# A change to a kernel

A Trainium2 kernel in Tile. Each change is traced through the code before it is run; then its result is given, and at the end why.

## The inputs

From the reference program:

~~~python
D_MODEL = 1024
BATCH = 1
SEQ = 512
DEPTH = 2
DEC_BATCH = 8
DEC_SEQ = 4
PAST_LEN = 256
PAGE_SIZE = 128
HEAD_DIM = 64
N_HEADS = D_MODEL // 128
N_KV_HEADS = max(2, N_HEADS // 4)
Q_PER_KV = N_HEADS // N_KV_HEADS
ATT_WIDTH = N_HEADS * HEAD_DIM
KV_WIDTH = N_KV_HEADS * HEAD_DIM
N_KV_STREAMS = 6
N_CACHED_STREAMS = 4
CMP_LEN = 32
CMP_STRIDE = 16
CMP_HIDDEN = 2 * HEAD_DIM
SEL_BLOCK = 64
SEL_TOPK = 16
N_LOCAL_BLOCKS = 2
WINDOW = 512
Q_BLOCK = 128
FORCED_SCORE = 1e4
POOL_WINDOWS = (2, 4, 8, 16)
N_POOL_GROUPS = 4
POOL_WIDTH = D_MODEL // 4
POOL_GROUP = POOL_WIDTH // N_POOL_GROUPS
POOL_MAX = 16
CONV_WIDTH = 3
CONV_DIM = D_MODEL // 4
D_FF = ((8 * D_MODEL // 3 + 127) // 128) * 128
ROPE_THETA = 10000.0
EPS = 1e-6
IN_SPLITS = (POOL_WIDTH, ATT_WIDTH, N_KV_STREAMS * KV_WIDTH, 3 * N_HEADS, CONV_DIM, CONV_DIM, CONV_DIM, D_MODEL, D_MODEL, D_MODEL)
IN_WIDTH = sum(IN_SPLITS)
kernel_name = 'nsa_pool_conv_hybrid_step'
~~~

The reference program's inputs, by name, type and shape:

~~~text
x_prompt: float32 [1, 512, 1024]
x_sample: float32 [8, 4, 1024]
cache_kv: float32 [2, 20, 128, 4, 2, 64]
cache_win: float32 [2, 8, 256, 2, 2, 64]
state_pool: float32 [2, 8, 15, 256]
state_conv: float32 [2, 8, 2, 256]
state_ffn: float32 [2, 8, 2, 2816]
page_table: int32 [8, 2]
norm_mix: float32 [2, 1024]
w_in: float32 [2, 1024, 5400]
pool_w: float32 [2, 4, 64, 64]
pool_scale: float32 [2, 256]
cmp_pe: float32 [2, 2, 32, 64]
cmp_w1: float32 [2, 2, 2048, 128]
cmp_w2: float32 [2, 2, 128, 64]
conv_w: float32 [2, 3, 256]
w_br_pool: float32 [2, 256, 1024]
w_br_nsa: float32 [2, 512, 1024]
w_br_conv: float32 [2, 256, 1024]
w_out: float32 [2, 1024, 1024]
norm_ffn: float32 [2, 1024]
ffn_up: float32 [2, 1024, 5632]
ffn_conv: float32 [2, 3, 2816]
ffn_down: float32 [2, 2816, 1024]
norm_final: float32 [1024]
~~~

## The kernel

This version passes the check below. Parts that the changes do not touch are left out, as marked.

~~~python
import numpy as np
import concourse.bass as bass
import concourse.tile as tile
from concourse import mybir
F32 = mybir.dt.float32
F32R = mybir.dt.float32r
I32 = mybir.dt.int32
AF = mybir.ActivationFunctionType
OP = mybir.AluOpType
AX = mybir.AxisListType
LABEL = None
L = 2
D = 1024
KT = 8
NP = 512
NS = 8
ND = 4
NT = NP + NS * ND
HF = NT // 2
PAST = 256
DFF = 2816
FT = DFF // 128
NPG = 20
NEG = -1.0e30
EXT = 2 + NP + NS * 6
CBW = NS * 128 + 256 + 16
NBLK = NS * 16 + 32 + 1
CHUNKS = ((0, 4), (4, 8), (8, 12), (12, 16), (16, 19), (19, 22))
O_POOL, O_Q, O_KV, O_NG = 0, 256, 768, 1536
O_CB, O_CC, O_CX = 1560, 1816, 2072
O_GP, O_GN, O_GC = 2328, 3352, 4376
POOLW = (2, 4, 8, 16)
def _cols(spec):
    off, out = 0, {}
    for name, n in spec:
        out[name] = (off, off + n)
        off += n
    return out, off
NM, NM_W = _cols([("g_mix", 16), ("g_ffn", 16), ("g_fin", 8)])
S1, S1_W = _cols([("pscale", 2), ("convw", 6), ("pe", 64), ("st_conv", 32), ("st_pool", 240)])
S2, S2_W = _cols([("ffnw", 66), ("st_ffn", 352)])
CS, CS_W = _cols([("ident", 128), ("causal", 128), ("mcmp", 128), ("gsel", 8), ("invc", 32)])
C1, C1_W = _cols([("cosc", NBLK), ("sinc", NBLK)])
C2, C2_W = _cols([("mext", 128), ("pick", 256)])
Z_TILES = ([O_KV + 0, O_KV + 128, O_KV + 256, O_KV + 512]
# ... lines 46 to 49 left out
def _consts():
    out = [np.zeros((128, w), np.float32) for w in (CS_W, C1_W, C2_W)]
    def put(name, a):
        for c, cols in zip(out, (CS, C1, C2)):
            if name in cols:
                s, e = cols[name]
                c[:a.shape[0], s:e] = a.reshape(a.shape[0], -1)
# ... lines 57 to 60 left out
    pos = np.concatenate([np.arange(NP), np.tile(PAST + np.arange(ND), NS)]).astype(np.float32)
    ang = (pos[None, :] * iv[:, None]).astype(np.float32).astype(np.float64)
    rope = np.stack([np.cos(ang), np.sin(ang) * sg]).astype(np.float32)
    pc = np.concatenate([np.tile(16 * np.arange(16) + 31, NS), 16 * np.arange(32) + 31, [0]]).astype(np.float32)
# ... lines 65 to 79 left out
    pk = np.zeros((32, 2, 128), np.float32)
# ... lines 81 to 90 left out
def pack(inp):
    f = {k: np.asarray(v) for k, v in inp.items()}
    A = np.ascontiguousarray
# ... lines 94 to 100 left out
    def put(l, name, a):
        d, cols = (s1, S1) if name in S1 else (s2, S2)
        s, e = cols[name]
        d[l, :, s:e] = a.reshape(128, e - s)
    def fm(v):
        return v.reshape(-1, 128).T
# ... lines 107 to 109 left out
    for l in range(L):
# ... lines 111 to 117 left out
        put(l, "st_ffn", f["state_ffn"][l].reshape(NS, 2, FT, 128).transpose(3, 2, 0, 1))
    out["norms"], out["sm1"], out["sm2"] = nm, s1, s2
    out["pt"] = A(f["page_table"].reshape(1, 16))
    c = f["cache_kv"]
# ... lines 122 to 132 left out
    for t in Z_TILES:
        if isinstance(t, tuple):
            b = O_Q + t[1] * 64
            m = np.concatenate([wi[:, :, b:b + 64], wi[:, :, b + 256:b + 320]], axis=2)
        else:
            m = wi[:, :, t:t + 128]
        tiles.append(m.reshape(L, KT, 128, 128).transpose(0, 2, 1, 3))
    out["w_in"] = A(np.stack(tiles, axis=1))
    out["w_ng"] = A(wi[:, :, O_NG:O_NG + 24].reshape(L, KT, 128, 24).transpose(0, 2, 1, 3))
    def mt(a):
        k, n = a.shape[1] // 128, a.shape[2] // 128
        return a.reshape(L, k, 128, n, 128).transpose(0, 3, 2, 1, 4)
# ... lines 145 to 148 left out
    out["up"] = A(mt(f["ffn_up"]))
    out["down"] = A(mt(f["ffn_down"]))
    pw = np.zeros((L, 128, 2, 128), np.float32)
    for g in range(4):
# ... lines 153 to 162 left out
OUTS = {
    "yT": (128, KT, NT), "kvT": (L, 4, 128, NT), "wT": (L, 2, 128, NT), "wcK": (L, 128, NS * PAST),
    "wcV": (L, 128, NS * 256), "poP": (L, 2, 128, 15), "poS": (L, 2, 128, NS * 15),
    "co": (L, 128, 2, 18), "fo": (L, 128, FT, 18),
}
def unpack(r):
    y = r["yT"].transpose(2, 1, 0).reshape(NT, D)
    y_p = y[:NP].reshape(1, NP, D)
    y_s = y[NP:].reshape(NS, ND, D)
    kv = r["kvT"].transpose(0, 3, 1, 2).reshape(L, NT, 4, 2, 64)
    kv_p = kv[:, :NP].reshape(L, 1, NP, 4, 2, 64)
    kv_s = kv[:, NP:].reshape(L, NS, ND, 4, 2, 64)
    wn = r["wT"].transpose(0, 3, 1, 2).reshape(L, NT, 2, 2, 64)
    win_p = wn[:, :NP].reshape(L, 1, NP, 2, 2, 64)
    kc = r["wcK"].reshape(L, 2, 64, NS, PAST).transpose(0, 3, 4, 1, 2)
    vc = r["wcV"].reshape(L, 128, NS, 2, 128).transpose(0, 2, 3, 1, 4).reshape(L, NS, PAST, 2, 64)
    win_s = np.concatenate([np.stack([kc, vc], axis=3), wn[:, NP:].reshape(L, NS, ND, 2, 2, 64)], axis=2)
    po_p = r["poP"].transpose(0, 3, 1, 2).reshape(L, 1, 15, 256)
    po_s = r["poS"].reshape(L, 2, 128, NS, 15).transpose(0, 3, 4, 1, 2).reshape(L, NS, 15, 256)
    def st(a, n):
        a = a.transpose(0, 3, 2, 1).reshape(L, 18, n)
        return a[:, :2].reshape(L, 1, 2, n), a[:, 2:].reshape(L, NS, 2, n)
    co_p, co_s = st(r["co"], 256)
    fo_p, fo_s = st(r["fo"], DFF)
    C = np.ascontiguousarray
    return tuple(C(a) for a in (y_p, y_s, kv_p, kv_s, win_p, win_s, po_p, po_s, co_p, co_s, fo_p, fo_s))
class Task:
    def __init__(self, name, evac, w, x, m, pre, mode, stage):
        self.name, self.evac, self.w, self.x, self.m = name, evac, w, x, m
        self.pre, self.mode, self.stage = pre, mode, stage
class Trunk:
    def __init__(self, tc, ins, outs, ctx, slots=47, work=9, fill=1.6, look=3, lag=3, pk=(0, 4), np_=4, nps=2, pm=7):
        self.tc, self.nc, self.i, self.o = tc, tc.nc, ins, outs
        pool = lambda name, **k: ctx.enter_context(tc.tile_pool(name=name, **k))
        self.cp = pool("cp", bufs=1)
        self.wp = pool("wp", bufs=4)
        self.bp = pool("bp", bufs=3)
        self.tp = pool("tp", bufs=slots)
        self.kp = pool("kp", bufs=work)
        self.dp = pool("dp", bufs=1, space=bass.MemoryType.DRAM)
        self.sp = pool("sp", bufs=2)
        self.ps = pool("ps", bufs=1, space=bass.MemoryType.PSUM)
        self.n = 0
        self.pk, self.np_, self.nps, self.pm = pk, np_, nps, pm
        self.fill, self.look, self.lag = fill, look, lag
    def nm(self, p):
        self.n += 1
        return f"{p}{self.n}"
    def T(self, w=NT, dt=F32):
        return self.tp.tile([128, w], dt, tag="T", name=self.nm("t"))
    def W(self, w=NT, dt=F32, tag="W", bufs=None):
        return self.kp.tile([128, w], dt, tag=tag, bufs=bufs, name=self.nm(tag))
    def B(self, w=2592, dt=F32):
        return self.bp.tile([128, w], dt, tag="B", name=self.nm("b"))
    def S(self, w, tag, dt=F32):
        return self.sp.tile([128, w], dt, tag=tag, bufs=1 if w >= 90 and tag not in ("cm", "pg") else 2, name=self.nm(tag))
    def psum(self, tag, bufs):
        return self.ps.tile([128, 512], F32, tag=tag, bufs=bufs, name=self.nm("p" + tag))
    def G(self):
        return self.psum("g", 3)
    def PS(self):
        return self.psum("s", self.nps)
    def PT(self):
        return self.psum("t", 4 - self.nps)
    def PO(self):
        return self.psum("o", 1)
    def c(self, name):
        for t, cols in ((self.cst, CS), (self.cst1, C1), (self.cst2, C2)):
            if name in cols:
                s, e = cols[name]
                return t[:, s:e]
    def sm(self, name):
        t, cols = (self.sm1, S1) if name in S1 else (self.sm2, S2)
        s, e = cols[name]
        return t[:, s:e]
    def load(self, ap, n, m=128):
        raw = self.wp.tile([128, 8, 128], F32, tag="raw", bufs=2, name=self.nm("wr"))
        r = raw.rearrange("p a b -> p (a b)")[:, :n * m].rearrange("p (a b) -> p a b", b=m)
        self.nc.sync.dma_start(r, ap)
        return r
    def weights(self, ap, n, m=128, whole=False, fill=False):
# ... lines 244 to 248 left out
        for k0 in range(0, n, 4):
            k1 = min(n, k0 + 4)
            hi = self.wp.tile([128, 4, 128], F32R, tag="hi", name=self.nm("wh"))
            lo = self.wp.tile([128, 4, 128], F32R, tag="lo", name=self.nm("wl"))
            h = hi.rearrange("p a b -> p (a b)")[:, :(k1 - k0) * m].rearrange("p (a b) -> p a b", b=m)
            w = lo.rearrange("p a b -> p (a b)")[:, :(k1 - k0) * m].rearrange("p (a b) -> p a b", b=m)
            nc.scalar.copy(h, r[:, k0:k1])
            (nc.gpsimd if fill and k0 in self.pk else nc.vector).tensor_sub(w, r[:, k0:k1], h)
            out += [(h[:, k], w[:, k]) for k in range(k1 - k0)]
        return out
    def mm3(self, p, w, x, cs, m, a, b):
        (wh, wl), (xh, xl) = w, x
        self.nc.tensor.matmul(p[:m, :HF], wh, xh[:, cs], start=a, stop=False)
        self.nc.tensor.matmul(p[:m, :HF], wh, xl[:, cs], start=False, stop=False)
        self.nc.tensor.matmul(p[:m, :HF], wl, xh[:, cs], start=False, stop=b)
    def half(self, p, hf, w, x, m):
        cs = slice(hf * HF, hf * HF + HF)
        for k in range(len(w)):
            self.mm3(p, w[k], x[k], cs, m, k == 0, k == len(w) - 1)
            yield 0.354
    def halves(self, ps, fn, m=128):
        for hf in range(2):
            fn(ps[hf][:m, :HF], slice(hf * HF, hf * HF + HF))
    def split(self, src, scale=None, w=NT):
        hi, lo = self.T(w, F32R), self.T(w, F32R)
        if scale is None:
            self.nc.scalar.copy(hi, src)
            self.nc.vector.tensor_sub(lo, src, hi)
        else:
            self.nc.scalar.activation(hi, src, AF.Copy, scale=scale)
            self.nc.vector.scalar_tensor_tensor(lo, src, scale, hi, op0=OP.mult, op1=OP.subtract)
        return hi, lo
    def square_sum(self, x, k, by, add):
        nc = self.nc
        q = self.T() if k == 0 or add is None else self.W()
        if by is nc.scalar:
            nc.scalar.square(q, x)
        else:
            by.tensor_mul(q, x, x)
        if k == 0:
            self.acc, self.side = q, None
        elif add is None:
            self.side = q
        else:
            a = self.side if add is nc.gpsimd and self.side is not None else self.acc
            add.tensor_add(a, a, q)
        if k == KT - 1 and self.side is not None:
            nc.vector.tensor_add(self.acc, self.acc, self.side)
    def rstd_sum(self):
        LABEL and LABEL("rsum")
        nc = self.nc
        p = self.PO()
        for j in range(5):
            t0 = 128 * j if j < 4 else NT - 128
            nc.tensor.matmul(p[:, j:j + 1], self.acc[:, t0:t0 + 128], self.ones[:, 0:1], start=True, stop=True)
        v, y, t = self.S(5, "nv"), self.S(5, "ny"), self.S(5, "nt")
        it = self.S(5, "ni", I32)
        nc.vector.tensor_scalar(v, p[:, 0:5], 1.0 / D, 1e-6, op0=OP.mult, op1=OP.add)
        nc.vector.tensor_scalar(it, v.bitcast(I32), 1, None, op0=OP.logical_shift_right)
        nc.vector.tensor_scalar(y.bitcast(I32), it, -1.0, float(0x5f3759df), op0=OP.mult, op1=OP.add)
        for _ in range(3):
            nc.vector.scalar_tensor_tensor(t, y, -0.5, y, op0=OP.mult, op1=OP.mult)
            nc.vector.tensor_mul(t, t, v)
            nc.vector.scalar_tensor_tensor(y, t, 1.5, y, op0=OP.add, op1=OP.mult)
        self.ry = y
    def rstd_rows(self):
        LABEL and LABEL("rrow")
        nc = self.nc
        out, y = self.T(), self.ry
        p1, p2 = self.PO(), self.PT()
        for j in range(4):
            nc.tensor.transpose(p1[:, 128 * j:128 * j + 128], y[:, j:j + 1].to_broadcast([128, 128]), self.ident)
        nc.tensor.transpose(p2[:, 0:128], y[:, 4:5].to_broadcast([128, 128]), self.ident)
        nc.scalar.copy(out[:, 0:NP], p1)
        nc.scalar.copy(out[:, NP:NT], p2[:, 96:128])
        self.r = out
    def setup(self):
        nc, i = self.nc, self.i
        self.cst = self.cp.tile([128, CS_W], F32, name="cst")
        self.norms = self.cp.tile([128, NM_W], F32, name="norms")
        self.ones = self.cp.tile([128, 2], F32, name="ones")
        self.ptt = self.cp.tile([1, 16], I32, name="ptt")
        self.cst1 = self.cst2 = None
        nc.sync.dma_start(self.norms, i["norms"])
        nc.vector.memset(self.ones, 1.0)
        self.x = [self.T() for _ in range(KT)]
        for k in range(KT):
            nc.sync.dma_start(self.x[k], i["xT"][:, k])
            if k == 1:
                self.ahead(1)
        self.ahead(2)
        nc.sync.dma_start(self.cst, i["cst"])
        nc.sync.dma_start(self.ptt, i["pt"])
        self.ident = self.c("ident")
    def page(self, j):
        return self.nc.sync.value_load(self.ptt[0:1, j:j + 1], min_val=0, max_val=NPG - 1)
    def pages_cmp(self, l):
        nc = self.nc
        cb = [self.B(), self.B()]
        self.cb = [b.rearrange("p (g w) -> p g w", g=2) for b in cb]
    def pages_some(self, l, js):
        nc = self.nc
        for j in js:
            v = self.page(j)
            for st in range(2):
                nc.sync.dma_start(self.cb[st][:, :, 64 * j:64 * j + 64],
                                  self.i["pgA"][l, bass.ds(v, 1), :, st].rearrange("o p g n -> p (o g) n"))
    def sample_kv(self, l, G):
        nc, i, o = self.nc, self.i, self.o
        s, w = self.B(2048), self.B(2048)
        for n in range(8):
            v = self.page(8 * G + n)
            for b, a in ((0, "pgK"), (1024, "pgV")):
                nc.sync.dma_start(s[:, b + 128 * n:b + 128 * n + 128], i[a][l, bass.ds(v, 1)].rearrange("o p n -> p (o n)"))
        g = slice(1024 * G, 1024 * G + 1024)
        for b, a, c in ((0, "winK", "wcK"), (1024, "winV", "wcV")):
            nc.sync.dma_start(w[:, b:b + 1024], i[a][l, :, g])
            nc.sync.dma_start(o[c][l, :, g], w[:, b:b + 1024])
        return s, w
    def z_raw(self, ps):
        z = self.W()
        self.halves(ps, lambda p, cs: self.nc.vector.tensor_mul(z[:, cs], p, self.r[:, cs]))
        return z
    def z_rope(self, ps):
        nc = self.nc
        z, s, t = self.W(), self.W(), self.T()
        self.halves(ps, lambda p, cs: nc.scalar.copy(z[:, cs], p))
        for a, b in ((0, 32), (32, 0), (64, 96), (96, 64)):
            nc.sync.dma_start(s[a:a + 32], z[b:b + 32])
        nc.vector.tensor_mul(t, z, self.cosr)
        nc.gpsimd.tensor_mul(s, s, self.sinr)
        nc.vector.tensor_add(t, t, s)
        return t
    def k_stack(self, kr, off):
        nc = self.nc
        out = []
        for g in range(2):
            a, b = slice(64 * g, 64 * g + 64), slice(64 - 64 * g, 128 - 64 * g)
            k = self.T(off + NP, F32R)
            nc.scalar.copy(k[a, off:], kr[a, 0:NP])
            nc.vector.tensor_sub(k[b, off:], kr[a, 0:NP], k[a, off:])
            out.append(k)
        return out
    def v_stack(self, z):
        LABEL and LABEL("vst")
        nc = self.nc
        p = self.PT()
        for b in range(4):
            nc.tensor.transpose(p[:, 128 * b:128 * b + 128], z[:, 128 * b:128 * b + 128], self.ident)
        p = p.rearrange("p (b g d) -> p b g d", b=4, g=2)
        out = []
        for g in range(2):
            v = self.T(512, F32R).rearrange("p (b n) -> p b n", b=4)
            nc.scalar.copy(v[:, :, 0:64], p[:, :, g])
            nc.vector.tensor_sub(v[:, :, 64:128], p[:, :, g], v[:, :, 0:64])
            out.append(v)
        return out
    def cmp_prompt(self, st, z):
        nc = self.nc
        cb = self.cb[st]
        for g in range(2):
            for par in range(2):
                nc.gpsimd.tensor_copy(cb[64 * par:64 * par + 64, g, NS * 128:NS * 128 + 256],
                                      z[64 * g:64 * g + 64, par:NP:2])
        pe = self.sm("pe").rearrange("p (s g c) -> p s g c", s=2, g=2)
        nc.gpsimd.tensor_copy(cb[:, :, NS * 128 + 256:], pe[:, st])
    def compress(self, st, w):
        LABEL and LABEL("cmp")
        p = self.PS()
        cb = self.cb[st]
        for c in range(16):
            self.nc.tensor.matmul(p[:, :2 * NBLK], w[:, c], cb[:, :, c:c + 8 * (NBLK - 1) + 1:8],
                                  start=c == 0, stop=c == 15)
        return p
    def gelu(self, p):
# ... lines 424 to 426 left out
        W = 2 * NBLK
# ... lines 428 to 432 left out
        nc.scalar.activation(t, u, AF.Tanh, scale=0.7978845608028654)
        nc.vector.scalar_tensor_tensor(u, t, 1.0, h, op0=OP.add, op1=OP.mult)
        return u
    def cmp_k(self, hid):
        LABEL and LABEL("cmpk")
        nc = self.nc
        W = 2 * NBLK
        p1, p2 = self.PS(), self.PS()
# ... lines 441 to 476 left out
    def seq6(a, m0, m1):
        return a[:, 2 + NP:EXT].rearrange("p (s t) -> p s t", s=NS)[:, :, m0:m1]
    @staticmethod
    def seq4(a):
        return a[:, NP:NT].rearrange("p (s t) -> p s t", s=NS)
    def ext_conv(self, e, w):
        nc = self.nc
        y = self.W(EXT)
        n = EXT - 2
        nc.scalar.activation(y[:, 0:n], e[:, 0:n], AF.Copy, scale=w[:, 0:1])
        nc.vector.scalar_tensor_tensor(y[:, 0:n], e[:, 1:n + 1], w[:, 1:2], y[:, 0:n], op0=OP.mult, op1=OP.add)
        nc.vector.scalar_tensor_tensor(y[:, 0:n], e[:, 2:n + 2], w[:, 2:3], y[:, 0:n], op0=OP.mult, op1=OP.add)
        return y
    def ext_prefix(self, e, st):
        nc = self.nc
        nc.gpsimd.memset(e[:, 0:2], 0.0)
        nc.gpsimd.tensor_copy(self.seq6(e, 0, 2), st.rearrange("p (s t) -> p s t", s=NS))
    def ext_last(self, e, o):
        nc = self.nc
        nc.gpsimd.tensor_copy(o[:, 0:2], e[:, NP:NP + 2])
        nc.gpsimd.tensor_copy(o[:, 2:18].rearrange("p (s t) -> p s t", s=NS), self.seq6(e, 4, 6))
    def conv_mix(self, j, zc, zx, zb):
        nc, l = self.nc, self.l
        e = self.W(EXT)
        self.ext_prefix(e, self.sm("st_conv")[:, 16 * j:16 * j + 16])
        nc.gpsimd.tensor_mul(e[:, 2:2 + NP], zc[:, 0:NP], zx[:, 0:NP])
        nc.gpsimd.tensor_mul(self.seq6(e, 2, 6), self.seq4(zc), self.seq4(zx))
        self.ext_last(e, self.coO[:, j])
        y = self.ext_conv(e, self.sm("convw")[:, 3 * j:3 * j + 3])
        o = self.W()
        nc.gpsimd.tensor_mul(o[:, 0:NP], y[:, 0:NP], zb[:, 0:NP])
        nc.gpsimd.tensor_mul(self.seq4(o), self.seq6(y, 0, 4), self.seq4(zb))
        return self.split(o)
    def pool_mix(self, j, ps):
# ... lines 511 to 526 left out
        for step in range(2 if j == 0 else 4):
# ... lines 528 to 535 left out
            if h >= 0:
                P = slice(64 * h, 64 * h + 64)
                W = POOLW[2 * j + h]
# ... lines 539 to 546 left out
    def pool_map(self, j, pd):
        LABEL and LABEL("pmap")
        nc = self.nc
        hi, lo = self.T(NT, F32R), self.T(NT, F32R)
        sc = self.sm("pscale")[:, j:j + 1]
        for hf in range(2):
            cs = slice(hf * HF, hf * HF + HF)
            p = self.PS()
            nc.tensor.matmul(p[:, :HF], self.pw[:, j], pd[:, cs], start=True, stop=True)
            nc.scalar.activation(hi[:, cs], p[:, :HF], AF.Copy, scale=sc)
            nc.vector.scalar_tensor_tensor(lo[:, cs], p[:, :HF], sc, hi[:, cs], op0=OP.mult, op1=OP.subtract)
        self.yp[j] = (hi, lo)
    def nsa_gates(self, ps):
        nc = self.nc
        z = self.W()
        self.halves(ps, lambda p, cs: nc.vector.tensor_mul(z[0:24, cs], p, self.r[0:24, cs]), 24)
        nc.scalar.activation(z[0:24], z[0:24], AF.Tanh, scale=0.5)
        nc.vector.tensor_scalar(z[0:24], z[0:24], 0.5, 0.5, op0=OP.mult, op1=OP.add)
        return z
    def nsa_rows(self, z):
        LABEL and LABEL("nrow")
        nc = self.nc
        p = self.PT()
        for i in range(4):
            nc.tensor.transpose(p[:, 24 * i:24 * i + 24], z[0:24, 128 * i:128 * i + 128], self.ident[0:24, 0:24])
        nc.tensor.transpose(p[0:32, 96:120], z[0:24, NP:NT], self.ident[0:24, 0:24])
        self.gate = self.S(96, "gate").rearrange("p (i b h) -> p i b h", i=4, b=3)
        nc.vector.tensor_copy(self.gate, p[:, 0:96].rearrange("p (i b h) -> p i b h", i=4, b=3))
        gt = self.S(24, "gt")
        nc.vector.tensor_copy(gt[0:32], p[0:32, 96:120])
        self.gt32 = gt
    def nsa_sample(self):
        LABEL and LABEL("nsmp")
        nc, gt = self.nc, self.gt32
        p = self.PT()
        for G in range(2):
            nc.tensor.matmul(p[:, 24 * G:24 * G + 24], self.c("pick")[0:32, 128 * G:128 * G + 128], gt[0:32],
                             start=True, stop=True)
        t = self.S(48, "gq").rearrange("p (a h) -> p a h", h=8)
        nc.vector.tensor_mul(t, p[:, 0:48].rearrange("p (a h) -> p a h", h=8),
                             self.c("gsel")[:, None, :].to_broadcast([128, 6, 8]))
        self.gs = self.S(6, "gs")
        nc.vector.reduce_sum(self.gs, t, axis=AX.X)
    def sample_prep(self):
        LABEL and LABEL("smpp")
        nc = self.nc
        q = self.T(256)
        self.qbd = q.rearrange("p (s g r t) -> p s g r t", s=NS, g=2, r=4)
        nc.gpsimd.memset(q, 0.0)
        for g in range(2):
            a = slice(64 * g, 64 * g + 64)
            for r in range(4):
                nc.gpsimd.tensor_scalar(self.qbd[a, :, g, r], self.seq4(self.q[r][a]), 0.125, None, op0=OP.mult)
# ... lines 600 to 623 left out
        pm = self.W(512)
# ... lines 625 to 651 left out
        pt, p2 = self.W(512), self.W(256)
# ... lines 653 to 688 left out
    def head_rows(self, h, kk, i):
        LABEL and LABEL("hs")
        nc = self.nc
        kd = (self.ksel, self.kwin)[kk][h["g"]]
        def scores(c0, n):
            p = self.PS()
            for u, q in enumerate(h["q"]):
                nc.tensor.matmul(p[:, :n], q[:, 128 * i:128 * i + 128], kd[:, c0:c0 + n], start=u == 0, stop=u == 1)
            return p
# ... lines 698 to 707 left out
        p, c0, m = pr[-1]
        nc.vector.tensor_add(p[:, c0 + m - 128:c0 + m], p[:, c0 + m - 128:c0 + m], self.c("causal"))
        for u, (p, c0, m) in enumerate(pr):
# ... lines 711 to 715 left out
        for u, (p, c0, m) in enumerate(pr):
# ... lines 717 to 739 left out
    def head_cmp(self, h):
# ... lines 741 to 751 left out
        nc.vector.tensor_mul(lc, lc, self.gate[:, :, 0, h["hd"]])
        nc.vector.tensor_tensor(cm3, cm3, bc(lc), op=OP.mult)
    def head_cmp_turn(self, h):
        LABEL and LABEL("hct")
        nc = self.nc
        p = self.PT()
        for i in range(4):
            nc.tensor.transpose(p[0:32, 128 * i:128 * i + 128], h["cm3"][:, i], self.ident)
        c = self.W(512, F32R, "C", 1)
        nc.scalar.copy(c[0:32], p[0:32])
        nc.vector.tensor_sub(c[32:64], p[0:32], c[0:32])
        h["c"] = c
    def head_out(self, h, kk):
        LABEL and LABEL("ho")
        nc, g, r = self.nc, h["g"], h["r"]
        if kk == 0:
            o = h["o"] = self.PO()
            nc.tensor.matmul(o, self.vc[0:64, g], h["c"][0:64], start=True, stop=False)
        o, v, pt = h["o"], (self.vsel, self.vwin)[kk][g], h["t", kk]
        for j in (3, 2, 1, 0):
            w = 128 * (4 - j)
            for u, c0 in enumerate((640 * j, 2048 - 512 * j)):
                nc.tensor.matmul(o[:, 128 * j:512], v[:, j], pt[:, c0:c0 + w], start=False,
                                 stop=kk == 1 and j == 0 and u == 1)
        if kk == 1:
            a = slice(64 * g, 64 * g + 64)
            t = self.W(512)
            nc.scalar.copy(t[0:64], o[64:128])
            nc.vector.tensor_add(h["y"][a, 0:NP], o[0:64], t[0:64])
            if g == 1:
                self.yn[r] = self.split(h["y"])
    def attention(self, l):
        nc, i = self.nc, self.i
        hid = []
        for st in range(2):
            w = self.B(2048).rearrange("p (c n) -> p c n", c=16)
            nc.sync.dma_start(w, i["cw1"][l, st])
            yield 6.0
            p = self.compress(st, w)
            hid.append(self.gelu(p))
        yield 2.0
        self.cmp_k(hid[0])
# ... lines 794 to 798 left out
        for G in range(2):
            yield from self.sample_attn(G)
            if G == 0:
                self.kv.append(self.sample_kv(l, 1))
                yield 2.0
        units = [(n, kk, b) for n in range(8) for kk in range(2) for b in range(4)]
        heads = {0: self.head_q(0)}
        lag = self.lag
        for u in range(len(units) + lag + 3):
            if u < len(units):
                n, kk, b = units[u]
                self.head_rows(heads[n], kk, b)
                if kk == 1 and b == 1 and n < 7:
                    heads[n + 1] = self.head_q(n + 1)
                if kk == 0 and b == 3:
                    self.head_cmp(heads[n])
                yield self.fill / 2
            if 0 <= u - lag < len(units):
                n, kk, b = units[u - lag]
                self.head_turn(heads[n], kk, b)
                yield self.fill / 2
            if 0 <= u - lag - 2 < len(units):
                n, kk, b = units[u - lag - 2]
                if (kk, b) == (0, 3):
                    self.head_cmp_turn(heads[n])
                    yield self.fill / 2
            for d, k1 in ((lag + 4, 0), (lag + 1, 1)):
                if 0 <= u - d < len(units) and units[u - d][1:] == (k1, 3):
                    self.head_out(heads[units[u - d][0]], k1)
    def tasks(self, l):
        nc, i = self.nc, self.i
        T = []
        h = lambda: self.h
        def add(name, evac, w, x=h, m=128, pre=None, mode=None, stage="rest"):
            T.append(Task(f"{name}.{l}", evac, w, x, m, pre, mode, stage))
        def zt(m):
            return (i["w_in"][l, m], 8)
        def store(name, j, t):
            nc.sync.dma_start(self.o[name][l, j], t)
        def begin():
            self.l = l
            self.kc_tables = None
            self.sm1, self.cst1, self.cst2 = self.T(S1_W), self.T(C1_W), self.T(C2_W)
            for t, a in ((self.sm1, i["sm1"][l]), (self.cst1, i["cst1"]), (self.cst2, i["cst2"])):
                nc.sync.dma_start(t, a)
            self.pw = self.T(256).rearrange("p (a b) -> p a b", a=2)
            nc.sync.dma_start(self.pw, i["poolw"][l])
            self.w2 = self.T(384).rearrange("p (a b) -> p a b", a=3)
            nc.sync.dma_start(self.w2, i["cw2"][l])
            self.E = self.T(256).rearrange("p (s e) -> p s e", s=NS)
            self.Ev = self.T(256).rearrange("p (s e) -> p s e", s=NS)
            nc.gpsimd.memset(self.E, 0.0)
            nc.gpsimd.memset(self.Ev, 0.0)
# ... lines 852 to 858 left out
            for t, u in ((self.cosr, 0), (self.sinr, 1)):
                nc.sync.dma_start(t, i["rope"][u])
            self.pages_cmp(l)
        def raw_kv(j):
            def evac(ps):
                if j == 0:
                    nc.gpsimd.tensor_mul(self.cosr, self.cosr, self.r)
                    nc.gpsimd.tensor_mul(self.sinr, self.sinr, self.r)
                z = self.z_raw(ps)
                store("kvT", j, z)
                self.cmp_prompt(j, z)
            return evac
        add("zkc", raw_kv(0), zt(0), pre=begin, mode="norm", stage="z")
        add("zvc", raw_kv(1), zt(1), stage="z")
        pages = lambda a: lambda: self.pages_some(l, range(a, min(a + 3, 16)))
        def rope_k(name, out, j, off, e0):
            def evac(ps):
                z = self.z_rope(ps)
                store(out, j, z)
                setattr(self, name, self.k_stack(z, off))
                nc.gpsimd.tensor_copy(self.E[:, :, e0:e0 + 4], self.seq4(z))
            return evac
        add("zks", rope_k("ksel", "kvT", 2, 32, 16), zt(2), pre=pages(0), stage="z")
        add("zkw", rope_k("kwin", "wT", 0, 0, 20), zt(3), pre=pages(3), stage="z")
        def rope_q(r):
            def evac(ps):
                self.q[r] = self.z_rope(ps)
            return evac
        for r in range(4):
            add("zq", rope_q(r), zt(4 + r), pre=pages(6 + 3 * r), stage="z")
        def raw_v(name, out, j, e0):
            def evac(ps):
                z = self.z_raw(ps)
                store(out, j, z)
                nc.gpsimd.tensor_copy(self.Ev[:, :, e0:e0 + 4], self.seq4(z))
                self.later(1, lambda: setattr(self, name, self.v_stack(z)))
            return evac
        add("zvs", raw_v("vsel", "kvT", 3, 16), zt(8), stage="z")
        add("zvw", raw_v("vwin", "wT", 1, 20), zt(9), stage="z")
        def gates(ps):
            z = self.nsa_gates(ps)
            self.later(2, lambda: self.nsa_rows(z))
            self.later(3, self.nsa_sample)
        add("zng", gates, (i["w_ng"][l], 8), m=24, stage="z")
        def conv(j, nme):
            def evac(ps):
                self.zz[nme] = self.z_raw(ps)
                if nme == "b":
                    self.yc[j] = self.conv_mix(j, self.zz["c"], self.zz["x"], self.zz["b"])
                    if j == 1:
                        nc.sync.dma_start(self.o["co"][l], self.coO)
            return evac
        for j in range(2):
            for u, nme in enumerate("cxb"):
                add("zconv", conv(j, nme), zt(10 + 3 * j + u), stage="z" if j == 0 and u == 0 else "fill")
        def gate(key, m):
            def evac(ps):
                t = self.T() if self.mg[m] is None else self.W()
                self.halves(ps, lambda p, cs: nc.vector.tensor_mul(t[:, cs], p, self.r[:, cs]))
                nc.scalar.activation(t, t, AF.Tanh, scale=0.5)
                self.gt[key, m] = t
            return evac
        def branch(key, m):
            def evac(ps):
                t = self.gt.pop((key, m))
                self.halves(ps, lambda p, cs: nc.vector.scalar_tensor_tensor(t[:, cs], t[:, cs], 1.0, p,
                                                                             op0=OP.add, op1=OP.mult))
                if self.mg[m] is None:
                    self.mg[m] = t
                elif key == "n":
                    nc.vector.tensor_add(t, self.mg[m], t)
                    self.mg[m] = self.split(t, 0.5)
                else:
                    nc.gpsimd.tensor_add(self.mg[m], self.mg[m], t)
            return evac
        def pair(key, z0, k0, x, m0=0, m1=8):
            for m in range(m0, m1):
                add("gate", gate(key, m), zt(z0 + m), stage="fill")
                add("branch", branch(key, m), (i["br_a"][l, m, :, k0:k0 + 2], 2), x=x, stage="fill")
        pair("c", 18, 0, lambda: self.yc, 0, 6)
        def pool(j):
            def evac(ps):
                pd = self.pool_mix(j, ps)
                self.later(self.pm, lambda: self.pool_map(j, pd))
            return evac
        for j in range(2):
            add("zpool", pool(j), zt(16 + j), stage="fill")
        pair("c", 18, 0, lambda: self.yc, 6, 8)
        pair("p", 26, 2, lambda: self.yp)
        yn = lambda: self.yn
        add("gate", gate("n", 0), zt(34), stage="fill")
        add("gate", gate("n", 1), zt(35), stage="fill")
        def x_back():
            self.x = [self.T() for _ in range(KT)]
            for k in range(KT):
                nc.sync.dma_start(self.x[k], i["xT"][:, k] if l == 0 else self.xs[:, k])
        for m in range(8):
            add("branch", branch("n", m), (i["br_n"][l, m], 4), x=yn, pre=x_back if m == 7 else None)
            if m < 6:
                add("gate", gate("n", m + 2), zt(34 + m + 2))
        def update(m, gname):
            def evac(ps):
                self.halves(ps, lambda p, cs: nc.vector.tensor_add(self.x[m][:, cs], self.x[m][:, cs], p))
                if gname is not None:
                    self.norm_tile(m, l, gname)
            return evac
        for m in range(8):
            add("out", update(m, "g_ffn"), (i["w_out"][l, m], 8), x=lambda: self.mg, mode="k" if m == 0 else None)
        def begin_ffn():
            self.f = [None] * FT
            self.sm2 = self.T(S2_W)
            nc.sync.dma_start(self.sm2, i["sm2"][l])
            self.foO = self.T(18 * FT).rearrange("p (k n) -> p k n", k=FT)
        def up_a(m):
            def evac(ps):
                e = self.W(EXT)
                self.ext_prefix(e, self.sm("st_ffn")[:, 16 * m:16 * m + 16])
                q = NP - HF
                nc.vector.tensor_mul(e[:, 2:2 + HF], ps[0][:, :HF], self.r[:, 0:HF])
                nc.vector.tensor_mul(e[:, 2 + HF:2 + NP], ps[1][:, :q], self.r[:, HF:NP])
                nc.vector.tensor_mul(self.seq6(e, 2, 6), ps[1][:, q:HF].rearrange("p (s t) -> p s t", s=NS),
                                     self.seq4(self.r))
                self.ext_last(e, self.foO[:, m])
                y = self.ext_conv(e, self.sm("ffnw")[:, 3 * m:3 * m + 3])
                t = self.W(EXT)
                n = EXT - 2
                nc.scalar.activation(t[:, :n], y[:, :n], AF.Tanh, scale=0.5)
                nc.vector.scalar_tensor_tensor(t[:, :n], t[:, :n], 1.0, y[:, :n], op0=OP.add, op1=OP.mult)
                self.f[m] = t
            return evac
        def up_b(m):
            def evac(ps):
                z, t, f = self.W(), self.f[m], self.W()
                self.halves(ps, lambda p, cs: nc.vector.scalar_tensor_tensor(z[:, cs], p, 0.5, self.r[:, cs],
                                                                             op0=OP.mult, op1=OP.mult))
                nc.gpsimd.tensor_mul(f[:, 0:NP], t[:, 0:NP], z[:, 0:NP])
                nc.gpsimd.tensor_mul(self.seq4(f), self.seq6(t, 0, 4), self.seq4(z))
                self.f[m] = self.split(f)
                if m == FT - 1:
                    nc.sync.dma_start(self.o["fo"][l], self.foO)
            return evac
        def ups(c):
            for m in range(*CHUNKS[c]):
                add("upa", up_a(m), (i["up"][l, m], 8), pre=begin_ffn if m == 0 else None, mode="norm" if m == 0 else None)
                add("upb", up_b(m), (i["up"][l, FT + m], 8))
        def downs(c):
            k0, k1 = CHUNKS[c]
            gname = None if c < len(CHUNKS) - 1 else "g_mix" if l + 1 < L else "g_fin"
            for m in range(8):
                add("down", update(m, gname), (i["down"][l, m, :, k0:k1], k1 - k0), x=lambda: self.f[k0:k1])
        ups(0)
        for c in range(len(CHUNKS)):
            if c + 1 < len(CHUNKS):
                ups(c + 1)
            downs(c)
        return T
    def norm_tile(self, k, l, gname):
        nc = self.nc
        x = self.x[k]
        if k == 0:
            self.h = [None] * KT
        if gname != "g_fin":
            o = {"g_in": 0, "g_mix": 8 * l + 8, "g_ffn": 16 + 8 * l}[gname] + k
            g = self.norms[:, o:o + 1]
            hi, lo = self.T(NT, F32R), self.T(NT, F32R)
            nc.scalar.activation(hi, x, AF.Copy, scale=g)
            nc.vector.scalar_tensor_tensor(lo, x, g, hi, op0=OP.mult, op1=OP.subtract)
            self.h[k] = (hi, lo)
        if gname == "g_mix":
            if k == 0:
                self.xs = self.dp.tile([128, KT, NT], F32, name="xs")
            nc.sync.dma_start(self.xs[:, k], x)
        if gname != "g_in":
            self.square_sum(x, k, nc.scalar, nc.gpsimd if k < KT - 1 else nc.vector)
        else:
            side = k in (2, 5)
            self.square_sum(x, k, nc.gpsimd if side else nc.scalar, (None if k == 2 else nc.gpsimd) if side else nc.vector)
    def final(self):
        nc = self.nc
        self.rstd_sum()
        self.rstd_rows()
        for k in range(KT):
            t = self.W()
            nc.vector.scalar_tensor_tensor(t, self.x[k], self.norms[:, 32 + k:33 + k], self.r, op0=OP.mult, op1=OP.mult)
            nc.sync.dma_start(self.o["yT"][:, k], t)
    def later(self, n, fn):
        self.wait.append([n, fn])
    def tick(self):
        for w in self.wait:
            w[0] -= 1
        due, self.wait = [w for w in self.wait if w[0] <= 0], [w for w in self.wait if w[0] > 0]
        for _, fn in due:
            fn()
    def ahead(self, n):
        while self.nxt < min(len(self.tl), n):
            t = self.tl[self.nxt]
            self.got[self.nxt] = self.weights(*t.w, t.m, fill=t.stage == "fill" or self.nxt in (1,))
            self.nxt += 1
    def take(self, n):
        self.ahead(n + 1 + self.look)
        return self.got.pop(n)
    def emit(self):
        n = 0
        while n < len(self.tl):
            t = self.tl[n]
            yield True, n, 0.0
            LABEL and LABEL(t.name)
            w = self.take(n)
            if t.pre:
                t.pre()
            x = t.x()
            if t.mode is None:
                ps = []
                for hf in range(2):
                    p = self.G()
                    for us in self.half(p, hf, w, x, t.m):
                        yield False, n, us
                        LABEL and LABEL(t.name)
                    self.tick()
                    LABEL and LABEL(t.name)
                    ps.append(p)
                t.evac(ps)
                n += 1
                continue
            if t.mode == "k":
                ps = [self.PS(), self.PS()]
                self.outer(ps, w, x, range(len(w)), t.m)
                self.tick()
                LABEL and LABEL(t.name)
                t.evac(ps)
                n += 1
                continue
            u, v = self.tl[n + 1:n + 3]
            ps, w2 = [self.G(), self.G()], self.take(n + 1)
            qs = [self.PS(), self.PS()]
            for ks in (range(KT - 1), range(KT - 1, KT)):
                self.outer(ps, w, x, ks, t.m)
                self.outer(qs, w2, x, ks, u.m)
            self.tick()
            self.rstd_sum()
            w3, rs = self.take(n + 2), [self.G(), self.PT()]
            for hf in range(2):
                LABEL and LABEL(v.name)
                for _ in self.half(rs[hf], hf, w3, x, v.m):
                    pass
                if hf == 0:
                    self.rstd_rows()
            for a, p in ((t, ps), (u, qs), (v, rs)):
                if a.pre and a is not t:
                    a.pre()
                a.evac(p)
            n += 3
    def outer(self, ps, w, x, ks, m):
        for k in ks:
            for hf in range(2):
                self.mm3(ps[hf], w[k], x[k], slice(hf * HF, hf * HF + HF), m, k == 0, k == len(w) - 1)
    def pump(self, us, stage):
        us += self.debt
        while us > 0:
            if self.peek is None:
                self.peek = next(self.gen, None)
                if self.peek is None:
                    break
            new, n, d = self.peek
            if new and self.tl[n].stage != stage:
                break
            self.peek = None
            us -= d
        self.debt = min(us, 0.0)
    def run(self):
        with self.tc.manual_schedule(engines={mybir.EngineType.PE}):
            self.wait, self.got, self.nxt, self.peek, self.debt = [], {}, 0, None, 0.0
            self.tl = [t for l in range(L) for t in self.tasks(l)]
            self.setup()
            for k in range(KT):
                self.norm_tile(k, 0, "g_in")
            self.gen = self.emit()
            for l in range(L):
                self.pump(1e9, "z")
                self.debt = 0.0
                for us in self.attention(l):
                    self.pump(us, "fill")
                for st in ("fill", "rest"):
                    self.debt = 0.0
                    self.pump(1e9, st)
                self.debt = 0.0
            LABEL and LABEL("final")
            self.final()
def build(tc, ins, outs, **kw):
    from contextlib import ExitStack
    with ExitStack() as ctx:
        Trunk(tc, ins, outs, ctx, **kw).run()
def kernel(**inputs):
    import concourse.bacc as bacc
    from concourse.bass_utils import run_bass_kernel_spmd
    arrays = pack(inputs)
    nc = bacc.Bacc("TRN2", target_bir_lowering=False, num_devices=1)
    ins = {k: nc.dram_tensor(k, v.shape, mybir.dt.from_np(v.dtype), kind="ExternalInput").ap()
           for k, v in arrays.items()}
    outs = {k: nc.dram_tensor(k, s, F32, kind="ExternalOutput").ap() for k, s in OUTS.items()}
    with tile.TileContext(nc) as tc:
        build(tc, ins, outs)
    r = run_bass_kernel_spmd(nc, [arrays], core_ids=[0])
    return unpack(r.results[0])
~~~

## The check

Each version is built for the chip and then run in the instruction-level simulator with its race detector on. The run must end, and the outputs must be finite and agree with the reference within bounds. A version can fail by a data race, a semaphore race, a deadlock, NaN or inf, wrong values, a read of memory that it has not written, or a refusal by the build. The simulator fills memory that was never written with NaN and refuses most reads of bytes that still belong to an earlier tile. Tile gives a tile its slot at its first write; tiles of one tag take their slots in the order in which the code first writes them, while other ready work may be reordered; a deadlock over slots is found when the kernel is built. The race detector takes semaphore waits and drains, with what follows from them, as order. Queue order serves between TensorE's matmuls and transposes, except in the row-tile case below; on another engine it does not order a compute instruction's write after an earlier compute instruction's read, whatever the distance. It also counts as data races, when nothing orders them, two engines on one PSUM bank and 32-partition quadrant, reads included; two matmuls from different row tiles of one tiling mode into one bank and quadrant; and two Pool instructions in which different Q7 cores both read or both write the same 16 partitions, the cores being counted from each operand's start partition. A wait on an engine's compute instruction covers its earlier compute instructions. Most reads of SBUF or PSUM bytes last written under another tensor's name are refused, padding included.

## Change 1, to the kernel above

~~~diff
--- before.py
+++ after.py
@@ -187,11 +187,11 @@
     C = np.ascontiguousarray
     return tuple(C(a) for a in (y_p, y_s, kv_p, kv_s, win_p, win_s, po_p, po_s, co_p, co_s, fo_p, fo_s))
 class Task:
-    def __init__(self, name, evac, w, x, m, pre, mode, stage):
+    def __init__(self, name, evac, w, x, m, pre, mode, stage, halves):
         self.name, self.evac, self.w, self.x, self.m = name, evac, w, x, m
-        self.pre, self.mode, self.stage = pre, mode, stage
+        self.pre, self.mode, self.stage, self.halves = pre, mode, stage, halves
 class Trunk:
-    def __init__(self, tc, ins, outs, ctx, slots=47, work=9, fill=1.6, look=3, lag=3, pk=(0, 4), np_=4, nps=2, pm=7):
+    def __init__(self, tc, ins, outs, ctx, slots=47, work=9, fill=1.6, look=3, lag=3, pk=(0, 4), np_=4, nps=2, pm=7, by_pool=(1, 3, 5)):
         self.tc, self.nc, self.i, self.o = tc, tc.nc, ins, outs
         pool = lambda name, **k: ctx.enter_context(tc.tile_pool(name=name, **k))
         self.cp = pool("cp", bufs=1)
@@ -203,6 +203,7 @@
         self.sp = pool("sp", bufs=2)
         self.ps = pool("ps", bufs=1, space=bass.MemoryType.PSUM)
         self.n = 0
+        self.by_pool = by_pool
         self.pk, self.np_, self.nps, self.pm = pk, np_, nps, pm
         self.fill, self.look, self.lag = fill, look, lag
     def nm(self, p):
@@ -294,34 +295,35 @@
             add.tensor_add(a, a, q)
         if k == KT - 1 and self.side is not None:
             nc.vector.tensor_add(self.acc, self.acc, self.side)
-    def rstd_sum(self):
+    def rstd_sum(self, c0=0, n=NT):
         LABEL and LABEL("rsum")
         nc = self.nc
         p = self.PO()
-        for j in range(5):
-            t0 = 128 * j if j < 4 else NT - 128
+        nb = -(-n // 128)
+        for j in range(nb):
+            t0 = c0 + min(128 * j, n - 128)
             nc.tensor.matmul(p[:, j:j + 1], self.acc[:, t0:t0 + 128], self.ones[:, 0:1], start=True, stop=True)
-        v, y, t = self.S(5, "nv"), self.S(5, "ny"), self.S(5, "nt")
-        it = self.S(5, "ni", I32)
-        nc.vector.tensor_scalar(v, p[:, 0:5], 1.0 / D, 1e-6, op0=OP.mult, op1=OP.add)
+        v, y, t = self.S(nb, "nv"), self.S(nb, "ny"), self.S(nb, "nt")
+        it = self.S(nb, "ni", I32)
+        nc.vector.tensor_scalar(v, p[:, 0:nb], 1.0 / D, 1e-6, op0=OP.mult, op1=OP.add)
         nc.vector.tensor_scalar(it, v.bitcast(I32), 1, None, op0=OP.logical_shift_right)
         nc.vector.tensor_scalar(y.bitcast(I32), it, -1.0, float(0x5f3759df), op0=OP.mult, op1=OP.add)
         for _ in range(3):
             nc.vector.scalar_tensor_tensor(t, y, -0.5, y, op0=OP.mult, op1=OP.mult)
             nc.vector.tensor_mul(t, t, v)
             nc.vector.scalar_tensor_tensor(y, t, 1.5, y, op0=OP.add, op1=OP.mult)
-        self.ry = y
-    def rstd_rows(self):
+        return y
+    def rstd_rows(self, y, out, n=NT):
         LABEL and LABEL("rrow")
         nc = self.nc
-        out, y = self.T(), self.ry
-        p1, p2 = self.PO(), self.PT()
-        for j in range(4):
-            nc.tensor.transpose(p1[:, 128 * j:128 * j + 128], y[:, j:j + 1].to_broadcast([128, 128]), self.ident)
-        nc.tensor.transpose(p2[:, 0:128], y[:, 4:5].to_broadcast([128, 128]), self.ident)
-        nc.scalar.copy(out[:, 0:NP], p1)
-        nc.scalar.copy(out[:, NP:NT], p2[:, 96:128])
-        self.r = out
+        nb = -(-n // 128)
+        f, p = n // 128, self.PO()
+        q = p[:, 128 * f:] if f < 4 else self.PT()
+        for j in range(nb):
+            nc.tensor.transpose(p[:, 128 * j:128 * j + 128] if j < f else q[:, 0:128],
+                                y[:, j:j + 1].to_broadcast([128, 128]), self.ident)
+        nc.scalar.copy(out[:, 0:128 * f], p[:, 0:128 * f])
+        nc.scalar.copy(out[:, 128 * f:n], q[:, 128 * (f + 1) - n:128])
     def setup(self):
         nc, i = self.nc, self.i
         self.cst = self.cp.tile([128, CS_W], F32, name="cst")
@@ -829,8 +831,8 @@
         nc, i = self.nc, self.i
         T = []
         h = lambda: self.h
-        def add(name, evac, w, x=h, m=128, pre=None, mode=None, stage="rest"):
-            T.append(Task(f"{name}.{l}", evac, w, x, m, pre, mode, stage))
+        def add(name, evac, w, x=h, m=128, pre=None, mode=None, stage="rest", halves=(0, 1)):
+            T.append(Task(f"{name}.{l}", evac, w, x, m, pre, mode, stage, halves))
         def zt(m):
             return (i["w_in"][l, m], 8)
         def store(name, j, t):
@@ -1001,9 +1003,21 @@
             for m in range(*CHUNKS[c]):
                 add("upa", up_a(m), (i["up"][l, m], 8), pre=begin_ffn if m == 0 else None, mode="norm" if m == 0 else None)
                 add("upb", up_b(m), (i["up"][l, FT + m], 8))
+        def last(m, hf):
+            def evac(ps):
+                self.final_tile(m, hf, ps[0])
+                if m == KT - 1 and hf == 0:
+                    self.later(3, lambda: self.final_sum(0))
+                    self.later(6, lambda: self.final_rows(0))
+            return evac
         def downs(c):
             k0, k1 = CHUNKS[c]
-            gname = None if c < len(CHUNKS) - 1 else "g_mix" if l + 1 < L else "g_fin"
+            if c == len(CHUNKS) - 1 and l == L - 1:
+                for hf in range(2):
+                    for m in range(8):
+                        add("down", last(m, hf), (i["down"][l, m, :, k0:k1], k1 - k0), x=lambda: self.f[k0:k1], halves=(hf,))
+                return
+            gname = "g_mix" if c == len(CHUNKS) - 1 else None
             for m in range(8):
                 add("down", update(m, gname), (i["down"][l, m, :, k0:k1], k1 - k0), x=lambda: self.f[k0:k1])
         ups(0)
@@ -1017,7 +1031,7 @@
         x = self.x[k]
         if k == 0:
             self.h = [None] * KT
-        if gname != "g_fin":
+        if True:
             o = {"g_in": 0, "g_mix": 8 * l + 8, "g_ffn": 16 + 8 * l}[gname] + k
             g = self.norms[:, o:o + 1]
             hi, lo = self.T(NT, F32R), self.T(NT, F32R)
@@ -1033,14 +1047,36 @@
         else:
             side = k in (2, 5)
             self.square_sum(x, k, nc.gpsimd if side else nc.scalar, (None if k == 2 else nc.gpsimd) if side else nc.vector)
-    def final(self):
-        nc = self.nc
-        self.rstd_sum()
-        self.rstd_rows()
-        for k in range(KT):
-            t = self.W()
-            nc.vector.scalar_tensor_tensor(t, self.x[k], self.norms[:, 32 + k:33 + k], self.r, op0=OP.mult, op1=OP.mult)
-            nc.sync.dma_start(self.o["yT"][:, k], t)
+    def final_tile(self, m, hf, p):
+        nc = self.nc
+        cs = slice(hf * HF, hf * HF + HF)
+        nc.vector.tensor_add(self.x[m][:, cs], self.x[m][:, cs], p[:, :HF])
+        x = self.x[m][:, cs]
+        q = self.T() if m == 0 else self.W()
+        nc.scalar.square(q[:, cs], x)
+        if m == 0:
+            self.acc = q
+        else:
+            eng = nc.vector if hf == 1 and m > 5 else nc.gpsimd
+            eng.tensor_add(self.acc[:, cs], self.acc[:, cs], q[:, cs])
+        if m in self.by_pool:
+            nc.scalar.activation(x, x, AF.Copy, scale=self.norms[:, 32 + m:33 + m])
+    def final_sum(self, hf):
+        self.ry = self.rstd_sum(hf * HF, HF)
+    def final_rows(self, hf):
+        nc = self.nc
+        cs = slice(hf * HF, hf * HF + HF)
+        r = self.W()
+        self.rstd_rows(self.ry, r, HF)
+        for k0 in range(0, KT, 2):
+            t = self.W().rearrange("p (k n) -> p k n", k=2)
+            for k in (k0, k0 + 1):
+                if k in self.by_pool:
+                    nc.gpsimd.tensor_mul(t[:, k - k0], self.x[k][:, cs], r[:, :HF])
+                else:
+                    nc.vector.scalar_tensor_tensor(t[:, k - k0], self.x[k][:, cs], self.norms[:, 32 + k:33 + k], r[:, :HF],
+                                                   op0=OP.mult, op1=OP.mult)
+            nc.sync.dma_start(self.o["yT"][:, k0:k0 + 2, cs], t)
     def later(self, n, fn):
         self.wait.append([n, fn])
     def tick(self):
@@ -1069,7 +1105,7 @@
             x = t.x()
             if t.mode is None:
                 ps = []
-                for hf in range(2):
+                for hf in t.halves:
                     p = self.G()
                     for us in self.half(p, hf, w, x, t.m):
                         yield False, n, us
@@ -1095,14 +1131,15 @@
                 self.outer(ps, w, x, ks, t.m)
                 self.outer(qs, w2, x, ks, u.m)
             self.tick()
-            self.rstd_sum()
+            y = self.rstd_sum()
             w3, rs = self.take(n + 2), [self.G(), self.PT()]
             for hf in range(2):
                 LABEL and LABEL(v.name)
                 for _ in self.half(rs[hf], hf, w3, x, v.m):
                     pass
                 if hf == 0:
-                    self.rstd_rows()
+                    self.r = self.T()
+                    self.rstd_rows(y, self.r)
             for a, p in ((t, ps), (u, qs), (v, rs)):
                 if a.pre and a is not t:
                     a.pre()
@@ -1143,7 +1180,8 @@
                     self.pump(1e9, st)
                 self.debt = 0.0
             LABEL and LABEL("final")
-            self.final()
+            self.final_sum(1)
+            self.final_rows(1)
 def build(tc, ins, outs, **kw):
     from contextlib import ExitStack
     with ExitStack() as ctx:
~~~

### Trace

Step 1. Hunks in order.
- `Task` gains `halves`. No memory is touched.
- `Trunk.__init__` gains `by_pool=(1, 3, 5)`.
- `rstd_sum(c0, n)` sets its block count from n, returns y, and uses tag "o" in PSUM and the S tags nv, ny, nt and ni.
- `rstd_rows(y, out, n)` writes a caller's tile, through tag "o" and, if f is 4, tag "t".
- `add` passes `halves`.
- `last(m, hf)` is a new evac with two `later` calls. `downs` for the last chunk of layer 1 emits 16 one-half tasks.
- `norm_tile` drops its g_fin test.
- `final` becomes `final_tile`, `final_sum` and `final_rows`, touching x, `self.acc`, T and W tiles and yT.
- `emit` loops over `t.halves`. The norm branch allocates `self.r` itself.
- `run` ends with `final_sum(1)` and `final_rows(1)`.

Step 2. `rstd_sum` at full width. NT = 512 + 32 = 544 and HF = 272. `nb = -(-544 // 128)` = 5. `t0 = c0 + min(128 * j, n - 128)` gives 0, 128, 256, 384, 416, as before. With n = 272, nb = 3 and t0 - c0 = 0, 128, 144. For hf = 1 the starts are 272, 400, 416, and the last block ends at 544. All are in bounds. The S tiles shrink to 3 columns under tags whose slots are sized to the largest tile; every column later read, 0 to 2, is written by the `tensor_scalar` over `p[:, 0:nb]`.

Step 3. `rstd_rows` at full width: f = 4, so q is `self.PT()`, and the last copy reads `q[:, 640 - 544:128]`, which is 96:128, into 512:544. That is the old code. With n = 272: f = 2, `q = p[:, 256:]`, and blocks j = 0, 1 land at columns 0 and 128, j = 2 at 256. The copy of `q[:, 112:128]` fills out 256:272. Block 2 covers tokens 144 to 271, so its columns 112 to 127 are tokens 256 to 271. The values match. Everything sits in one bank: TensorE writes it first, ScalarE reads it afterwards, and Tile serialises same-bank pairs of two engines within a tile.

Step 4. Norm branch: does anyone still need `self.ry` from there? `y = self.rstd_sum()` is passed directly to `rstd_rows(y, self.r)`, and `self.r = self.T()` is made at the point where `out` was allocated before. The evacs of t, u and v use the new `self.r`, as before; that of zks does so through `self.cosr` and `self.sinr`, which zkc's evac multiplies by it.

Step 5. `emit` with one half. For `halves=(1,)` the loop makes one p, `half(p, 1, ...)` reads x columns 272:544 and writes `p[:, :272]`, and `ps` has one entry. `last` uses `ps[0]`. `take(n)` fetches each last-chunk weight set twice, once per pass; `ahead` reads `self.tl` in order, so each task gets its own matrices. The lambda `self.f[k0:k1]` is (19, 22), k1 - k0 = 3, and `self.f` holds split pairs by then, since `ups(5)` precedes `downs(4)`.

Step 6. `final_tile` operands. The PSUM add is on VectorE with one PSUM input. `nc.scalar.square(q[:, cs], x)` writes only `cs` of q. The sum into acc runs on gpsimd or vector, all operands in SBUF. For m in (1, 3, 5), ScalarE rescales x in place after the square has read it; Tile tracks that pair. g_fin starts at column 16 + 16 = 32, so `32 + m` is correct. `norm_tile` now never receives "g_fin": `downs` passes "g_mix" only when c = 5 and l = 0, giving o = 8 + k, so its dictionary lookup works.

Step 7. `final_rows` output. `self.W()` is 544 wide, and the rearrange with k = 2 gives n = 272. Both halves are written before the DMA to `yT[:, k0:k0+2, cs]`, whose shape is 128 x 2 x 272. In both branches r is read at `[:, :HF]`, which `rstd_rows` writes fully (0:256, then 256:272).

Step 8. Deferred calls: which accumulator does `final_sum(0)` see? The tasks run m = 0..7 with hf = 0, then m = 0..7 with hf = 1. In `emit`, `self.tick()` comes after a half's matmuls and before `t.evac(ps)`, one tick per one-half task.
- Task (m=7, hf=0): tick, then evac. `final_tile` adds into acc, then `self.later(3, lambda: self.final_sum(0))` queues count 3.
- Task (m=0, hf=1): tick, count 2. Evac: `q = self.T() if m == 0`, `nc.scalar.square(q[:, cs], x)` with cs = 272:544, then `if m == 0: self.acc = q`.
- Task (m=1, hf=1): tick, count 1. Evac adds into `self.acc[:, 272:544]`.
- Task (m=2, hf=1): tick, count 0, so `final_sum(0)` runs.

`final_sum(0)` calls `self.rstd_sum(0, 272)`, which evaluates `self.acc` at that moment. It is the tile made by (m=0, hf=1), not the one holding the first half's sum.

Step 9. Could that tile hold columns 0:272 from anywhere? Its writers are the square into 272:544 and the adds on `self.acc[:, cs]` with cs = 272:544. No memset, copy or DMA fills 0:272. The matmuls of `rstd_sum` have t0 = 0, 128, 144 and so read columns 0:128, 128:256 and 144:272, all of them unwritten in this tile. The lambda binds only the number 0, not the tile, and no local copy of the old acc exists. The first-half sum is never read. The slot belongs to tag T, 47 slots recycled through two layers, so the bytes were almost surely last written under an earlier tile's name; if not, they were never written. Either way the read is illegal for the simulator.

Step 10. Could the build stop earlier, over slots? T demand at the tail: 8 x tiles, up to 12 for the two f chunks, r, sm2, foO and one acc or two. In layer 0 the same stage also allocates 16 tiles of h, so layer 1 is lighter. W demand: one q per task, then r and four t. Each q is released after its add, which depends only on a square and acc. r depends on transposes already placed in PE order behind `final_sum`. The t tiles leave by DMA. No cycle appears. Tag "o" has one buffer: p of `rstd_sum` is released by the vector read before the transposes take it.

Step 11. `final_rows(0)` runs at count 6, at the tick of (m=5, hf=1), after `final_sum(0)` has set `self.ry` and before `final_sum(1)` replaces it. That order is sound. `final_sum(1)` reads columns 272:544 of the right tile, fully written. The SBUF pools keep their tile widths and counts, so space does not grow.

Step 12. Weighing. Races and deadlock find no support in the printed lines. The one certain fault, on every schedule, is the replacement of `self.acc` two tasks before the deferred first-half sum, which makes TensorE read columns 0:272 of a tile written only in 272:544. Any NaN or wrong value would come after that read. The expected first failure is a refused read of stale or unwritten memory.

Verdict before the run: it reads memory that it has not written, or goes out of bounds (chance of passing: 2 in 100).

### Result

The version read memory that it had not written, or went out of bounds.

~~~text
RuntimeError: Attempt to read data for sbuf tensor t3752_22606 (id: 2736) accessed memory that's potentially conflicting with
  - t3403_20361 (line 213, 
~~~

## Trying a fix

Steps 8 and 9 found it. t3752 is likely the accumulator that `self.acc = q` installs at m = 0, hf = 1. Line 213, `T`'s return, belongs to the conflicting t3403; the message is cut there. The second half must keep the first half's tile, writing only columns 272:544.

~~~diff
--- before.py
+++ after.py
@@ -1053,5 +1053,5 @@
         nc.vector.tensor_add(self.x[m][:, cs], self.x[m][:, cs], p[:, :HF])
         x = self.x[m][:, cs]
-        q = self.T() if m == 0 else self.W()
+        q = self.W() if m > 0 else self.T() if hf == 0 else self.acc
         nc.scalar.square(q[:, cs], x)
         if m == 0:
~~~

With one tile for both halves, `final_sum(0)` reads columns 0:272, all summed by hf = 0, while the hf = 1 square and adds touch only 272:544. `final_sum(1)` then reads 272:544. One T tile fewer is asked for, so space does not grow. The remaining risk is a fault behind the first, in the `final_rows` output, the W slots or the order of the tail, none of which has run yet; nothing printed points to one. Chance of passing: 90 in 100.

The patched version passed the check.

The pass confirms that one accumulator serves both halves and that no slot deadlock or tail fault lay behind; it was not run on a chip. The patch cures the fault and gives up only the second half's own accumulator tile; the ranges 0:272 and 272:544 stay disjoint. "The second half must keep the first half's tile" is too strong: binding the old tile when `final_sum(0)` is queued would also supply the right operand.

## Why change 1 failed

An attribute read inside a deferred lambda takes the value it has when the lambda runs; that follows from the code. The check adds the rule that most reads of bytes last written under another tensor's name are refused. Before the change `norm_tile` filled one accumulator at full width, and `final` called `rstd_sum` directly, with no rebinding in between. A chip would be harmed too (not run): tokens 0 to 271 would be scaled by a statistic of foreign bytes.

The trace in hindsight. The forecast was right. Step 8 decided it by counting the ticks, and step 9 showed that columns 0:272 have no writer; both recount correctly. The message settles step 9's open choice between never-written and recycled bytes: it reports an earlier tile's bytes. One slip in step 10: "W demand: one q per task" is false, since `q = self.T() if m == 0 else self.W()` gives 14 of the 16 tasks a W tile and two a T tile. Its question about slots is answered by the run of change 1 itself: a deadlock over slots is found when the kernel is built, and this version was built and stopped only at a read in the simulator. Step 5 leans on `weights`, which is partly left out, for the loads. No second fault was named, and none showed.

To carry over. When a change splits a computation into passes and defers a consumer through a lambda, count the ticks and check whether an attribute such as `self.acc` is rebound between queueing and running; the lambda reads the attribute late. Binding the tile when the call is queued, keeping one tile for all passes, or running the consumer before the rebinding each supplies the right operand.
